# A change to a kernel

A Trainium2 kernel in raw Bass. Each change is traced through the code before it is run; then its result is given, and at the end why.

## The inputs

From the reference program:

~~~python
D_MODEL = 1024
BATCH = 1
SEQ = 512
DEPTH = 2
GRID_W = 64
CTX_LEN = 256
EPS = 1e-6
F_GROUPS = 4
F_GROUP_DIM = D_MODEL // 16
F_WIDTH = F_GROUPS * F_GROUP_DIM
M_HEADS = 4
M_HEAD_DIM = 3 * D_MODEL // 32
M_WIDTH = M_HEADS * M_HEAD_DIM
M_CHUNK = 64
K_CONV = 5
A_HEADS = 4
A_NOPE = 64
A_ROPE = 32
A_V = 3 * D_MODEL // 32
A_WIDTH = A_HEADS * A_V
Q_LORA = D_MODEL // 4
KV_LORA = D_MODEL // 8
Q_BLOCK = 128
ROPE_THETA = 10000.0
MLP_HIDDEN = 4 * D_MODEL
IN_WIDTHS = (F_WIDTH, M_WIDTH, M_WIDTH, M_WIDTH, M_WIDTH, 4 * M_HEADS, Q_LORA, KV_LORA, A_ROPE)
IN_WIDTH = F_WIDTH + 4 * M_WIDTH + 4 * M_HEADS + Q_LORA + KV_LORA + A_ROPE
MIX_WIDTH = F_WIDTH + M_WIDTH + A_WIDTH
HEAD_DIM = 64
A_Q_HEADS = 8
A_KV_HEADS = 2
B_GROUPS = ((128, 1), (512, 4), (2048, 16))
B_HEADS = 4
N_B = len(B_GROUPS)
D_FF = 4 * D_MODEL
A_Q_W = A_Q_HEADS * HEAD_DIM
A_KV_W = A_KV_HEADS * HEAD_DIM
B_W = B_HEADS * HEAD_DIM
IN_W = sum(IN_SIZES)
_drawn_inputs = setup_inputs
def setup_inputs(seed=0):
    out = dict(first_inputs(seed))
    for name, value in second_inputs(seed + 1).items():
        if name != "x":
            out[name + "_2"] = value
    return out
def setup_inputs(seed=0):
    import zlib
    import numpy as np
    out = dict(_drawn_inputs(seed))
    spreads = {}
    factors = {'g_norm1': 8.0,
     'g_norm2': 4.667,
     'g_mlstm': 8.0,
     'g_q_norm': 8.0,
     'g_kv_norm': 8.0,
     'g_final': 3.007,
     'g_mix_2': 4.308,
     'q_norm_a_2': 8.0,
     'k_norm_a_2': 8.0,
     'q_norm_b_2': 8.0,
     'k_norm_b_2': 8.0}
    for name, (base, spread) in spreads.items():
        noise = np.random.default_rng([zlib.crc32(name.encode()), seed]).standard_normal(out[name].shape)
        drawn = base * np.exp(spread * noise) if base else spread * noise
        out[name] = __import__('jax').numpy.asarray(drawn.astype(out[name].dtype))
    for name, factor in factors.items():
        out[name] = (out[name] * factor).astype(out[name].dtype)
    return out
~~~

## The kernel

This version passes the check below. Parts that the changes do not touch are left out, as marked.

~~~python
from contextlib import ExitStack, contextmanager
import concourse.bass as bass
from concourse import mybir
P = 128
D = 1024
KC = D // P
S = 512
C = 256
T_ALL = S + C
NT = S // P
NTC = T_ALL // P
EPS = 1e-6
MH, MD = 4, 96
NOPE, ROPE, AV = 64, 32, 96
# ... lines 15 to 17 left out
TILE = 2048
# ... lines 19 to 21 left out
PCOLS = 128
NEG = -1e30
PB, PG1, PG2, PGQ, PGKV, PBI, PBF, PCONV, PGM = 0, 48, 56, 64, 66, 67, 68, 69, 109
PQA, PKA, PQB = 64, 65, 66
# ... lines 26 to 31 stand in the diff
F32R = mybir.dt.float32r
ALU = mybir.AluOpType
ACT = mybir.ActivationFunctionType
AX = mybir.AxisListType
class Tally:
    def __init__(self, engine, name, per_pass):
        self.e, self.name, self.per_pass = engine, name, per_pass
        self.count, self.frames, self.tile, self.path = {}, [], 0, ()
    def _value(self, key):
        value = self.count.get(key, 0)
        for i, per in self.frames:
            if per.get(key):
                value = value + i * per[key]
        return value
    def next(self, key, k=1):
        self.count[key] = self.count.get(key, 0) + k
        return self._value(key)
    def now(self, key, more=0):
        return self._value(key) + more
    @contextmanager
    def loop(self, n, name):
        where = (self.name, *self.path, name)
        per = self.per_pass.get(where, {})
        start = dict(self.count)
        tile = self.tile
        with self.e.Fori(0, n) as i:
            self.frames.append((i, per))
            self.path = (*self.path, name)
            yield i
            self.path = self.path[:-1]
            self.frames.pop()
        assert (self.tile - tile) % 2 == 0, where
        step = {k: v - start.get(k, 0) for k, v in self.count.items() if v != start.get(k, 0)}
        assert per in ({}, step), where
        self.per_pass[where] = step
        for k, v in step.items():
            self.count[k] += (n - 1) * v
def segments(n):
    return [(0, S)] if n == S else [(0, S), (S, n)]
def program(nc, io, per_pass):
    with ExitStack() as ctx:
        def sb(name, shape, dt=F32):
            return ctx.enter_context(nc.sbuf_tensor(name, shape, dt))
        def sem(name):
            return ctx.enter_context(nc.semaphore(name))
# ... lines 77 to 83 left out
        raw = [sb(f"raw{i}", [P, TILE]) for i in range(2)]
        arena = sb("arena", [P, ARENA])
        ident = sb("ident", [P, P])
        ones = sb("ones", [P, P])
        prm = sb("prm", [P, PCOLS])
        cact = sb("cact", [P, 4, KC, 2])
        mod = sb("mod", [P, 48, 2])
        gain = sb("gain", [P, 2, KC, 2])
        gfin = sb("gfin", [P, KC])
        eps = sb("eps", [P, 1])
        small = sb("small", [P, 80])
        mxg = sb("mxg", [P, 32])
        pp = [ctx.enter_context(nc.psum_tensor(f"pair{i}", [P, PAIR_COLS], F32)) for i in range(4)]
# ... lines 97 to 100 left out
        def area(off, *shape, parts=P):
            n = 1
            for s in shape:
                n *= s
            assert off + n <= ARENA, (off, shape)
            v = arena[0:parts, off:off + n]
            if len(shape) == 2:
                v = v.rearrange("p (a b) -> p a b", b=shape[1])
            if len(shape) == 3:
                v = v.rearrange("p (a b c) -> p a b c", b=shape[1], c=shape[2])
            return v
        raw_in = [sem(f"raw_in{i}") for i in range(2)]
        w_hi_done = sem("w_hi_done")
        w_lo_done = sem("w_lo_done")
# ... lines 115 to 117 left out
        pair_free = [sem(f"pair_free{i}") for i in range(4)]
        phase = sem("phase_done")
        phase_seen = sem("phase_seen")
# ... lines 121 to 123 left out
        const_in = {n: sem(f"const_in_{n}") for n in ("start", "fourier", "mla", "gqa", "dilated", "prm")}
        mod_in = [sem(f"mod_in{i}") for i in range(MOD_FIRST)]
        mod_used = sem("mod_used")
        act_dve = sem("act_dve")
# ... lines 128 to 130 left out
        dve_pe = sem("dve_pe")
# ... lines 132 to 149 left out
        head_w = sem("head_weights_in")
        out_done = sem("out_done")
        x_in = sem("x_in")
        x_done = sem("x_chunk_final")
# ... lines 154 to 159 stand in the diff
        maxt_sb = sem("max_rows_in_sbuf")
        st_ready = sem("scores_t_ready")
        st_probs = sem("probs_t_in_sbuf")
        st_used = sem("probs_t_used")
        st_free = sem("outputs_read")
        dl_scores = sem("dilated_scores")
        dl_unit_free = sem("dilated_unit_free")
        dl_max = sem("dilated_maxima")
        dl_shift = sem("dilated_shift_ready")
        dl_masked = sem("dilated_scores_masked")
# ... lines 170 to 180 stand in the diff
        n_r = area(3 * T_ALL, T_ALL)
        n_t = [area((4 + i) * T_ALL, T_ALL) for i in range(2)]
        n_f = [area((6 + i) * T_ALL, T_ALL) for i in range(2)]
        m_r = [area((8 + i) * T_ALL, T_ALL) for i in range(2)]
# ... lines 185 to 191 left out
        g_negm = area(0, T_ALL, parts=36)
# ... lines 193 to 259 left out
        d_y = [x[:, 2 * i:2 * i + 2, S:T_ALL] for i in range(2)]
        d_sum, d_res = x[:, 4:6, S:T_ALL], x[:, 6:8, S:T_ALL]
        d_mx = [mxg[:, 8 * i:8 * i + 8].rearrange("p (a b) -> p a b", b=2) for i in range(3)]
        gate = [area(i * KC * S, KC, S) for i in range(2)]
# ... lines 264 to 269 stand in the diff
        c_ss = small[:, 56:62]
        c_rr = small[:, 62:68]
        def head_units(n_q, q, k, v, scale, dv, chunks_ctx, p, pt, y):
            out = []
            for i in range(n_q):
# ... lines 275 to 277 left out
                out.append(dict(
                    s=[(q[:, i * P:(i + 1) * P], k[:, a:b], a, b) for a, b in keys], lo=lo, hi=hi, scale=scale,
# ... lines 280 to 314 left out
        def dil_mask(n):
            at, k = ((0, 448), (448, 448), (896, P), (896 + P, P))[n]
# ... lines 317 to 334 left out
        def decay_parts(j, d, ctx_q):
            cols, diag = spans(j, d, ctx_q)
            out = []
            for lo, hi in cols:
                if diag is None or not lo <= diag < hi:
                    out.append((negm_b[d], lo, hi))
                    continue
# ... lines 342 to 344 left out
                if diag + P < hi:
                    out.append((negm_b[d], diag + P, hi))
            return out
        S_PAIR = (1, 0, 1, 0, 1, 0)
# ... lines 349 to 367 stand in the diff
            sp.dma_start(io["out"], x[:, :, 0:S]).then_inc(out_done, 16)
            sp.wait_ge(out_done, 16)
        @block.tensor
        def _(pe):
            t = Tally(pe, "pe", per_pass)
            pe.sem_inc(tile_used, 2)
            pe.sem_inc(mod_used, MOD_FIRST)
            pe.sem_inc(pv_done, 2)
            pe.sem_inc(st_used, 3)
            pe.sem_inc(dl_used, 3)
            def barrier():
                pe.drain().then_inc(phase, 1)
                pe.wait_ge(phase, t.next(phase, 4))
                pe.sem_inc(phase_seen, 1)
            def take_pair(p):
                pe.wait_ge(pair_free[p], t.next(pair_free[p]))
            def pair_read(p):
                pe.wait_ge(pair_free[p], t.now(pair_free[p], 1))
            def tile():
                slot = t.tile % 2
                t.tile += 1
                pe.wait_ge(w_lo_done, t.next("w_pe") + 2)
# ... lines 390 to 392 left out
            def feature_job(w, kc, rows, c0, m, width, rhs, n, p, signal, k_wait=None):
# ... lines 394 to 403 left out
            def plain_job(p, parts, signal):
                take_pair(p)
                for out, a, b, first, last in parts:
                    mm = pe.matmul(out, a, b, start=first, stop=last)
                mm.then_inc(signal, 1)
            U, H = (u_hi, u_lo), (h_hi, h_lo)
            def token_job(w, c0, m, width, toks, p, signal):
                take_pair(p)
                for at, tok in toks:
                    for k in range(KC):
                        for i, (a, b) in enumerate(passes(H, w)):
# ... lines 415 to 447 stand in the diff
                j = 0
                for _ in range(tiles):
                    w = tile()
# ... lines 451 to 453 left out
                    for c in range(per_tile):
                        feature_job(w, kc, rows, c * P, P, c_wide, U, n, j % 2,
                                    tile_used if c == per_tile - 1 else job_dve)
                        j += 1
            def mlp_group(n, layer, i, first_group):
# ... lines 459 to 463 left out
                for half in range(2):
                    w = tile()
                    for c in range(4):
                        first = (lambda k: pe.wait_ge(hid_lo, t.next(hid_lo) + 2)) if half == 0 and c == 0 else None
                        feature_job(w, 4, P, c * P, P, 512, U, n, c % 2, tile_used if c == 3 else job_dve, first)
# ... lines 469 to 475 stand in the diff
                    mlp_group(n, layer, i + 1, False)
                mlp_group(n, layer, HID // GRP - 1, False)
            def fourier(n):
                w = tile()
                for c in range(2):
                    feature_job(w, KC, P, c * P, P, 256, H, n, c, tile_used if c else job_act,
# ... lines 482 to 487 stand in the diff
                    tok = slice(i * P, (i + 1) * P)
                    plain_job(i % 2, [(pp[i % 2][:, c * 256:(c + 1) * 256], f_pf[:, c, tok], f_b, True, True)
                                      for c in range(2)], job_dve)
                pair_read(0)
                pair_read(1)
                for c in range(2):
                    cols = [slice(c * 256 + a * P, c * 256 + (a + 1) * P) for a in range(2)]
                    parts = [(pp[c][:, 0:S], f_v[:, i, cols[a]], f_c[:, a, i, :], i + a == 0, i == NT - 1 and a == 1)
                             for i in range(NT) for a in range(2)]
                    if n > S:
                        parts += [(pp[c][:, S:n], f_v[:, NT + i, cols[a]], f_cc[:, a, i, :], i + a == 0, i + a == 2)
                                  for i in range(2) for a in range(2)]
                    plain_job(c, parts, job_act)
                out_proj(2, P, n, 1, 8, 1024)
            def mlstm(n):
# ... lines 503 to 512 left out
                pe.wait_ge(dve_pe, t.next(dve_pe))
# ... lines 514 to 523 left out
                def turn_output():
                    pe.wait_ge(dve_pe, t.next(dve_pe))
# ... lines 526 to 530 left out
                for h in range(MH):
                    for d in range(2):
                        pe.wait_ge(dve_pe, t.next(dve_pe))
# ... lines 534 to 541 left out
                    pe.wait_ge(dve_pe, t.next(dve_pe, 2))
                    def scores(j):
                        p = S_PAIR[j]
                        key = slice(258 + j * P, 258 + (j + 1) * P) if j < NT else slice((j - NT) * P, (j - NT + 1) * P)
                        parts = [(pp[p][:, 0:S], co[1][:, key], co[0][:, 258:258 + S], True, True)]
# ... lines 547 to 550 left out
                    for j in range(NTC):
# ... lines 552 to 555 left out
                        for d in range(2):
                            pe.wait_ge(weighted, t.next(weighted))
                            for lo, hi in spans(j, d, ctx_q)[0]:
                                for at in range(lo, hi, P):
                                    i = at // P
                                    col = i * 97 if i < NT else S + (i - NT) * 97
                                    first = j == i == 0 or j == i == NT
# ... lines 563 to 568 left out
                pe.wait_ge(dve_pe, t.next(dve_pe))
                out_proj(MH, MD, n, 2, 4, 512)
            def attend(units):
                m = len(units)
                for k in steps(units):
# ... lines 574 to 588 left out
                    if 0 <= k - 3 < m:
                        u = units[k - 3]
                        pe.wait_ge(y_done, t.next(y_done))
                        if u["yt"]:
                            width, col = u["yt"]
# ... lines 594 to 604 left out
            def mla(n):
# ... lines 606 to 620 left out
                for h in range(MH):
# ... lines 622 to 629 left out
                    for i in range(NTC):
                        at = i * AV if i < 3 else S + (i - 3) * AV
# ... lines 632 to 727 left out
            def dilated():
# ... lines 729 to 736 left out
                def scores(n, b, by_key):
# ... lines 738 to 742 left out
                    first = True
                    for at, width, c, w in dil_blocks(n):
                        for fixed, window in ((hi[0], hi[1]), (lo[0], hi[1]), (hi[0], lo[1])):
                            for hh in range(2):
                                rows = slice(64 * hh, 64 * hh + 64)
# ... lines 748 to 750 left out
                            first = False
# ... lines 752 to 757 left out
                def turn(b):
                    pe.wait_ge(dl_max, t.next(dl_max))
                    take_unit(b)
                    for a in range(2):
                        for c in range(NT):
                            mm = pe.transpose(dil_unit(b)[0:2, a, c * P:(c + 1) * P], d_mx[a][:, c, :], ident[:])
                    mm.then_inc(dl_scores, 1)
                def by_key(n, b):
# ... lines 766 to 769 left out
                    parts = [(at, width, d_nat[:, w]) for at, width, _, w in dil_blocks(n)] if n < 2 else [(0, S, d_res)]
                    for at, width, shift in parts:
                        for hh in range(2):
                            rows = slice(64 * hh, 64 * hh + 2)
# ... lines 774 to 867 left out
                    for c in range(2):
                        feature_job(w, KC, P, c * P, P, 256, H, S, c, tile_used if c else job_dve)
            barrier()
            first_mod()
# ... lines 872 to 877 stand in the diff
                norm(n)
                mlp(n, layer)
            norm(S)
            for layer in range(2, 4):
                norm(S)
# ... lines 883 to 885 left out
                norm(S)
# ... lines 887 to 889 left out
        def _(act):
            t = Tally(act, "act", per_pass)
            for p in range(4):
                act.sem_inc(pair_free[p], 1)
            act.sem_inc(st_probs, 2)
            def barrier():
                act.drain().then_inc(phase, 1)
                act.wait_ge(phase, t.next(phase, 4))
                act.sem_inc(phase_seen, 1)
            def finish(ins, *signals):
                ins.then_inc(own_act, 1)
                act.wait_ge(own_act, t.next(own_act))
                for s in signals:
                    act.sem_inc(s, 1)
            def split():
                slot = t.tile % 2
                t.tile += 1
                act.wait_ge(raw_in[slot], t.next(raw_in[slot], 16))
                act.wait_ge(tile_used, t.next("split"))
                act.activation(w_hi[slot][:], raw[slot][:], ACT.Copy).then_inc(w_hi_done, 1)
            def job(last=False):
                if last:
                    act.wait_ge(tile_used, t.now("split", 1))
                else:
                    act.wait_ge(job_act, t.next(job_act))
            def rsqrt_mean(out, psum, width, p, to=act_dve):
                finish(act.activation(out, psum, ACT.Ln, bias=eps[0:out.shape[0], 0:1], scale=1.0 / width),
                       *([pair_free[p]] if p is not None else []))
# ... lines 918 to 936 stand in the diff
                act.activation(n_sq[j % 2][:, 0:n], x[:, j, 0:n], ACT.Square).then_inc(act_dve, 1)
            def norm(n, which=None, fresh=False, early=None):
                if fresh:
                    for j in range(KC):
                        square(j, n)
                barrier()
                if early:
                    early()
                job()
                if which is None:
                    rsqrt_mean(n_r[:, 0:n], pp[0][:, 0:n], D, 0)
                    return
                finish(act.activation(n_r[:, 0:n], pp[0][:, 0:n], ACT.Ln, bias=eps[:, 0:1], scale=1.0 / D), pair_free[0])
                finish(act.activation(n_r[:, 0:n], n_r[:, 0:n], ACT.Exp, scale=-0.5), act_dve, act_pool)
                for j in range(KC):
                    if j % 2:
                        act.wait_ge(dve_act, t.next(dve_act))
                    else:
                        act.wait_ge(t_even, t.next(t_even))
                    for s, (a, b) in enumerate(segments(n)):
                        ins = act.activation(h_hi[:, j, a:b], n_t[j % 2][:, a:b], ACT.Identity,
                                             bias=mod[:, 24 * which + j, s:s + 1], scale=gain[:, which, j, s:s + 1])
                    ins.then_inc(act_dve, 1)
            def mlp(n, layer):
# ... lines 961 to 982 left out
                if layer < 3:
                    act.dma_start(prm[:], io["prm"][layer + 1]).then_inc(const_in["prm"], 16)
# ... lines 985 to 990 left out
            def fourier_constants():
                act.dma_start(arena[:, 8 * T_ALL:8 * T_ALL + F_CONST], io["fconst"]).then_inc(const_in["fourier"], 16)
            def fourier(n):
                split()
                for c in range(2):
                    job(last=c == 1)
                    act.activation(f_pf[:, c, 0:n], pp[c][:, 0:n], ACT.Copy).then_inc(pair_free[c], 1)
                for c in range(2):
                    job()
                    act.activation(u_hi[:, c, 0:n], pp[c][:, 0:n], ACT.Copy).then_inc(act_dve, 1)
                split()
            def mlstm(n):
# ... lines 1003 to 1014 left out
                act.activation(ga, ga, ACT.Ln, bias=ones[0:36, 0:1]).then_inc(act_dve, 1)
                for v in range(2):
                    split()
                    for i in range(3):
# ... lines 1019 to 1021 left out
                        act.activation(va[:, 2 * i:2 * i + 2, 2 * v:2 * v + 2, 0:MD], src, ACT.Copy)\
                           .then_inc(pair_free[p], 1)
                job()
                act.activation(emc.rearrange("p a b -> p (a b)"), pp[1][:, 0:NTC * 36], ACT.Exp).then_inc(pair_free[1], 1)
# ... lines 1026 to 1032 left out
                def normalise():
                    act.wait_ge(dve_act, t.next(dve_act))
                    act.activation(hsq[:, 0:nt, :], hh0[:, 0:nt, :], ACT.Square).then_inc(act_dve, 1)
                    act.wait_ge(dve_act, t.next(dve_act))
                    rsqrt_mean(c_rr[:, 0:nt], c_ss[:, 0:nt], MD, None)
                def output(h):
                    act.wait_ge(dve_act, t.next(dve_act))
                    act.activation(u_hi[0:MD, h, 0:n], yf[:, 0:n], ACT.Copy).then_inc(act_dve, 1)
                project()
                for h in range(MH):
# ... lines 1043 to 1048 left out
                    for a in range(2):
                        act.wait_ge(dve_act, t.next(dve_act))
                        act.activation(ce[a][:, 0:770], co[a][:, 0:770], ACT.Sigmoid).then_inc(act_dve, 1)
# ... lines 1052 to 1134 left out
            def gqa():
# ... lines 1136 to 1162 left out
                act.activation(g_nm[64:72, :], bank(2)[0:8, :], ACT.Copy, scale=-1.0).then_inc(maxt_sb, 1)
                def sums(j):
                    act.wait_ge(st_used, t.now("st_base") + 4 * (j + 1) + 3)
                    act.activation(g_sum[0:64, :], bank(4 + 2 * (j % 2))[64:128, :], ACT.Copy)
                    act.activation(g_sum[64:128, :], bank(5 + 2 * (j % 2))[0:64, :], ACT.Copy).then_inc(act_dve, 1)
                def high(j):
                    act.wait_ge(dve_act, t.next(dve_act))
                    act.activation(u6_hi[:, j, :], g_y[j % 2], ACT.Copy).then_inc(act_dve, 1)
# ... lines 1171 to 1182 left out
            def dilated():
                barrier()
                act.dma_start(arena[:, 0:B0], io["brope"][1]).then_inc(const_in["dilated"], 16)
                act.dma_start(d_mask, io["mask"]).then_inc(const_in["dilated"], 16)
# ... lines 1187 to 1191 left out
                def values(g, i):
# ... lines 1193 to 1197 left out
                    ins.then_inc(pair_free[i], 1)
                def shifts():
                    act.wait_ge(dve_act, t.next(dve_act))
                    act.activation(d_nat[64:66, :], d_nat[0:2, :], ACT.Copy)
                    act.activation(d_res[64:66], d_res[0:2], ACT.Copy).then_inc(dl_shift, 1)
                def probs(pr, n, b):
# ... lines 1204 to 1206 left out
                    finish(act.activation(d_p[(4 * pr + n) % 3][:, :, 0:k], dil_unit(b)[:, :, 0:k], ACT.Exp,
                                          scale=64 ** -0.5),
                           dl_probs, *((pair_free[2], pair_free[3]) if b else (dl_unit_free,)))
                def sums():
                    act.wait_ge(dl_used, t.next(dl_used, 4) + 3)
                    act.activation(d_sum[0:64], halves(bank(6)[64:128, :]), ACT.Copy)
                    act.activation(d_sum[64:128], halves(bank(7)[0:64, :]), ACT.Copy).then_inc(act_dve, 1)
                def high(pr):
                    act.activation(halves(u6_hi[:, 4 + pr, :]), d_y[pr], ACT.Copy).then_inc(act_dve, 1)
# ... lines 1216 to 1248 left out
            def gates():
                barrier()
                for i in range(8):
                    split()
                    for c in range(2):
                        job(last=c == 1)
                        act.activation(gate[i // 4][:, 2 * (i % 4) + c, :], pp[c][:, 0:S], ACT.Sigmoid)\
                           .then_inc(pair_free[c], 1)
                exp_table()
                barrier()
                for i in range(4):
                    split()
                    for c in range(2):
                        act.wait_ge(dve_act, t.next(dve_act))
                        act.activation(h_hi[:, 2 * i + c, 0:S], mx_f[2 * c], ACT.Copy).then_inc(act_dve, 1)
                barrier()
                for i in range(4):
                    split()
# ... lines 1267 to 1282 stand in the diff
                norm(n, 1)
                mlp(n, layer)
            norm(S)
            for layer in range(2, 4):
                norm(S, 0, fresh=layer == 2)
# ... lines 1288 to 1290 left out
                norm(S, 1)
# ... lines 1292 to 1294 left out
        def _(dve):
            t = Tally(dve, "dve", per_pass)
            dve.sem_inc(w_lo_done, 2)
            dve.sem_inc(sq_free, 2)
            dve.sem_inc(decay_free, 2)
            dve.sem_inc(num_free, 1)
            dve.sem_inc(yt_free, 1)
            dve.sem_inc(rope_done, 2)
            dve.sem_inc(max_done, 2)
            dve.sem_inc(st_free, 2)
            dve.sem_inc(dl_unit_free, 1)
            dve.sem_inc(dl_out_free, 1)
            dve.sem_inc(mod_folded, MOD_RING)
            def barrier():
                dve.drain().then_inc(phase, 1)
                dve.wait_ge(phase, t.next(phase, 4))
                dve.sem_inc(phase_seen, 1)
            def finish(ins, *signals):
                ins.then_inc(own_dve, 1)
                dve.wait_ge(own_dve, t.next(own_dve))
                for s in signals:
                    dve.sem_inc(s, 1)
            def split():
                slot = t.tile % 2
# ... lines 1319 to 1321 left out
                dve.tensor_tensor(w_lo[slot][:], raw[slot][:], w_hi[slot][:].bitcast(F32), ALU.subtract)\
                   .then_inc(w_lo_done, 1)
            def job(last=False):
                if last:
                    dve.wait_ge(tile_used, t.now("split", 1))
                else:
                    dve.wait_ge(job_dve, t.next(job_dve))
            def heard(k=1):
                dve.wait_ge(act_dve, t.next(act_dve, k))
            def residual(j, n, p, which, squares=False):
# ... lines 1332 to 1334 left out
                if not squares:
                    ins.then_inc(pair_free[p], 1)
# ... lines 1337 to 1342 left out
            def add_square(j, n):
                heard()
                if j == 0:
                    ins = dve.tensor_copy(n_acc[:, 0:n], n_sq[0][:, 0:n])
                else:
                    ins = dve.tensor_tensor(n_acc[:, 0:n], n_acc[:, 0:n], n_sq[j % 2][:, 0:n], ALU.add)
                finish(ins, sq_free, *([dve_pe] if j == KC - 1 else []))
# ... lines 1350 to 1357 left out
            def fold(layer, s, w, sums, vectors, signal):
                dve.wait_ge(mod_in[s], t.next(mod_in[s], 16))
                dve.sem_inc(phase_seen, 1)
                for k in range(KC):
                    for v in range(vectors):
                        out, c = sums[:, v, :], cact[:, layer, k, v:v + 1]
                        if k == 0:
                            ins = dve.tensor_scalar(out, w[:, k, :], c, None, ALU.mult)
                        else:
                            ins = dve.scalar_tensor_tensor(out, w[:, k, :], c, out, ALU.mult, ALU.add)
# ... lines 1368 to 1397 stand in the diff
                    for j in range(KC):
                        finish(dve.scalar_tensor_tensor(x[:, j, 0:n], x[:, j, 0:n], gfin[:, j:j + 1], n_r[:, 0:n],
                                                        ALU.mult, ALU.mult), x_done)
                    return
                def scaled(j):
                    finish(dve.tensor_tensor(n_t[j % 2][:, 0:n], x[:, j, 0:n], n_r[:, 0:n], ALU.mult), dve_act)
                scaled(1)
                for j in range(KC):
                    if j % 2 == 0:
                        dve.wait_ge(t_even, t.next(t_even))
                        if j:
                            scaled(j + 1)
                    for s, (a, b) in enumerate(segments(n)):
                        ins = dve.tensor_scalar(n_f[j % 2][:, a:b], n_t[j % 2][:, a:b], gain[:, which, j, s:s + 1],
                                                mod[:, 24 * which + j, s:s + 1], ALU.mult, ALU.add)
                    finish(ins)
                    heard()
                    dve.tensor_tensor(h_lo[:, j, 0:n], n_f[j % 2][:, 0:n], H32[:, j, 0:n], ALU.subtract)\
                       .then_inc(h_ready, 1)
            def mlp(n, layer):
                def ring_fold(s):
                    if layer < 3:
                        dve.wait_ge(mod_used, t.next(mod_used) + MOD_FIRST - MOD_RING)
# ... lines 1421 to 1434 left out
                            job(last=c == 3)
                            residual(4 * half + c, n, c % 2, 1, last and layer < 3)
                group(False)
                with t.loop(HID // GRP - 2, f"mlp{layer}"):
# ... lines 1439 to 1447 stand in the diff
                for c in range(2):
                    heard()
                    dve.tensor_tensor(u_lo[:, c, 0:n], pp[c][:, 0:n], U32[:, c, 0:n], ALU.subtract)\
                       .then_inc(pair_free[c], 1)
                out_proj(n, 1, 8)
            def mlstm(n):
# ... lines 1454 to 1478 left out
                ins.then_inc(dve_pe, 1)
                split()
                job()
                dve.tensor_copy(ac.rearrange("p a b -> p (a b)"), pp[0][:, 0:NTC * 36]).then_inc(pair_free[0], 1)
# ... lines 1483 to 1487 left out
                def normalise(h):
# ... lines 1489 to 1510 left out
                    dve.tensor_tensor(hh0[:, 0:nt, :], hh0[:, 0:nt, :],
                                      c_rr[:, 0:nt].unsqueeze(2).to_broadcast([P, nt, MD]), ALU.mult).then_inc(dve_pe, 1)
# ... lines 1513 to 1520 left out
                for h in range(MH):
                    for d in range(2):
                        row = 32 * d + h
                        dve.tensor_scalar(nms[d], g_negm, ident[0:36, row:row + 1], None, ALU.mult).then_inc(dve_pe, 1)
# ... lines 1525 to 1559 left out
                    dve.wait_ge(pv_done, t.now(pv_done, 2))
# ... lines 1561 to 1580 left out
                        dve.tensor_scalar(nbc[:, c:c + 1], mxc[:, c:c + 1], -u["scale"], None, ALU.mult)\
# ... lines 1582 to 1739 left out
            def gates():
# ... lines 1741 to 1744 left out
                for i in range(4):
                    split()
                    for c in range(2):
# ... lines 1748 to 1750 left out
                        dve.tensor_tensor(a, pp[c][:, 0:S], gate[0][:, j, :], ALU.mult)
                        finish(dve.tensor_tensor(b, pp[c][:, S:2 * S], gate[1][:, j, :], ALU.mult), pair_free[c])
                        finish(dve.tensor_tensor(a, a, b, ALU.add), dve_act)
                        heard()
                        dve.tensor_tensor(h_lo[:, j, 0:S], a, H32[:, j, 0:S], ALU.subtract)
                barrier()
                for i in range(4):
                    split()
                    for c in range(2):
# ... lines 1760 to 1772 stand in the diff
                norm(n, 1)
                mlp(n, layer)
            norm(S)
            for layer in range(2, 4):
                norm(S, 0, fresh=layer == 2)
# ... lines 1778 to 1780 left out
                norm(S, 1)
# ... lines 1782 to 1784 left out
        def _(pool):
            t = Tally(pool, "pool", per_pass)
            pool.sem_inc(hid_full, 2)
            pool.sem_inc(hid_lo, 2)
            def barrier():
                pool.drain().then_inc(phase, 1)
                pool.wait_ge(phase, t.next(phase, 4))
                pool.sem_inc(phase_seen, 1)
            def norm(n):
                barrier()
                pool.wait_ge(act_pool, t.next(act_pool))
                for j in range(0, KC, 2):
                    if j:
                        pool.wait_ge(h_ready, t.next(h_ready, 2) - 1)
                    pool.tensor_tensor(n_t[0][:, 0:n], x[:, j, 0:n], n_r[:, 0:n], ALU.mult).then_inc(t_even, 1)
                t.next(h_ready, 2)
# ... lines 1801 to 1835 left out
            def rope_cos(count, qg, qc):
                for i in range(count):
                    pool.wait_ge(act_pool, t.next(act_pool))
                    pool.wait_ge(rope_done, t.next(rope_done))
                    pool.tensor_tensor(qc[i % 2], qg[i % 2], b_cos, ALU.mult).then_inc(pool_dve, 1)
# ... lines 1841 to 1851 left out
            for layer in range(2, 4):
# ... lines 1853 to 1855 left out
                pool.wait_ge(const_in["gqa"], t.next("gqa", 16))
                rope_cos(5, g_qg, g_qc)
                barrier()
                pool.wait_ge(const_in["dilated"], t.next("dilated", 32))
# ... lines 1860 to 1881 left out
def _weights(a):
    import numpy as np
    tiles = []
# ... lines 1885 to 1947 left out
def _constants():
# ... lines 1949 to 1960 left out
    parts = []
# ... lines 1962 to 1967 left out
    row, col = np.arange(S) // 64, np.arange(S) % 64
# ... lines 1969 to 1998 left out
def _pack(a):
# ... lines 2000 to 2008 left out
    prm = np.zeros((4, P, PCOLS), f4)
    cv = np.zeros((4, P, KC, 2), f4)
    modw = np.zeros((4 * MODT, P, KC * 256), f4)
    headw = np.zeros((2 * MH, P, HEADW), f4)
    for l in range(4):
        first = l < 2
# ... lines 2015 to 2038 left out
        else:
            prm[l, :, PQA] = np.tile(a["q_norm_a_2"][i], 2)
            prm[l, :, PKA] = np.tile(a["k_norm_a_2"][i], 2)
            for g in range(3):
                prm[l, :, PQB + 2 * g] = np.tile(a["q_norm_b_2"][i, g], 2)
                prm[l, :, PQB + 2 * g + 1] = np.tile(a["k_norm_b_2"][i, g], 2)
    out.update(prm=prm, cv=np.ascontiguousarray(cv.transpose(1, 0, 2, 3).reshape(P, -1)), modw=modw, headw=headw)
    return out
_OUT = (P, KC, S)
def build(nc, arrays, per_pass):
    io = {k: nc.dram_tensor(f"in_{k}_dram", v.shape, F32, kind="ExternalInput").ap() for k, v in arrays.items()}
    io["out"] = nc.dram_tensor("out_dram", _OUT, F32, kind="ExternalOutput").ap()
# ... lines 2051 to 2063 left out
~~~

## The check

Each version is built for the chip and then run in the instruction-level simulator with its race detector on. The run must end, and the outputs must be finite and agree with the reference within bounds. A version can fail by a data race, a semaphore race, a deadlock, NaN or inf, wrong values, a read of memory that it has not written, or a refusal by the build. The simulator fills memory that was never written with NaN and refuses most reads of bytes that still belong to an earlier tile.

## Change 1, to the kernel above

~~~diff
--- before.py
+++ after.py
@@ -26,6 +26,7 @@
 MODT = 24
 MASK_COLS = 2 * 448 + 2 * P
 MOD_FIRST, MOD_RING = 6, 3
+MOD_EARLY, MOD_NORM, MOD_FOLD = 14, 4, 6
 ARENA = 15360
 N_PHASES = 1 + 2 * 5 + 1 + 2 * 6 + 1
 F32 = mybir.dt.float32
@@ -154,6 +155,10 @@
         h_ready = sem("h_chunk_ready")
         t_even = sem("x_scaled_even")
         mod_folded = sem("mod_folded")
+        fold_done = sem("first_fold_done")
+        fold_used = sem("first_fold_used")
+        rows_in = sem("mod_rows_in_sbuf")
+        rows_turned = sem("mod_rows_turned")
         max_scores = sem("max_scores_ready")
         max_done = sem("max_reduced")
         maxt = sem("max_transposed")
@@ -170,11 +175,11 @@
         dl_probs = sem("dilated_probs_in_sbuf")
         dl_used = sem("dilated_probs_used")
         dl_out_free = sem("dilated_outputs_read")
-        mod_first = [area(i * KC * 256, KC, 256) for i in range(MOD_FIRST)]
+        mod_first = [area(3 * T_ALL + i * KC * 256, KC, 256) for i in range(5)]
         mod_ring = [area(12 * T_ALL + i * KC * 256, KC, 256) for i in range(MOD_RING)]
-        cvec = area(MOD_FIRST * KC * 256, 4, KC, 2)
-        cexp = area(MOD_FIRST * KC * 256 + 4 * KC * 2, 4, KC, 2)
-        fold_first = [area(MOD_FIRST * KC * 256 + 8 * KC * 2 + i * S, 2, 256) for i in range(MOD_FIRST // 2)]
+        M0 = 3 * T_ALL + 5 * KC * 256
+        rows_first, rows_last = area(M0, 1024, parts=2), area(M0 + 1024, 512, parts=2)
+        fold_first = [area(M0 + 1024 + i * S, 2, 256) for i in range(2)]
         fold_ring = [area(4 * T_ALL + i * S, 2, 256) for i in range(MOD_RING)]
         n_sq = [area(i * T_ALL, T_ALL) for i in range(2)]
         n_acc = area(2 * T_ALL, T_ALL)
@@ -264,6 +269,7 @@
         mx_f = [area(2 * KC * S + i * S, S) for i in range(4)]
         mxc, nbc, rsc, rrc = (small[:, i * 8:(i + 1) * 8] for i in range(4))
         g_mx = mxg[:].rearrange("p (a b) -> p a b", b=8)
+        cvec = small[:, 0:64].rearrange("p (a b c) -> p a b c", b=KC, c=2)
         c_den = small[:, 32:38]
         c_mx = small[:, 38:44]
         c_rd = [small[:, 44:50], small[:, 50:56]]
@@ -349,19 +355,30 @@
         @block.sync
         def _(sp):
             t = Tally(sp, "sp", per_pass)
-            sp.dma_start(x[:].rearrange("p a b -> p (a b)"), io["xt"]).then_inc(x_in, 16)
-            with t.loop(MODT // MOD_FIRST, "mod") as i:
-                for s in range(MOD_FIRST):
-                    used = t.next(mod_used)
-                    if s % 2 == 0:
-                        sp.wait_ge(mod_used, used)
-                        sp.dma_start(mod_first[s].rearrange("p a b -> p (a b)"), io["modw"][i * MOD_FIRST + s])\
-                          .then_inc(mod_in[s], 16)
+            def mod_tile(ti, slot):
+                sp.dma_start(mod_first[slot].rearrange("p a b -> p (a b)"), io["modw"][ti]).then_inc(mod_in[slot], 16)
+            for ti in range(MOD_EARLY):
+                if ti == 3:
+                    sp.dma_start(x[:].rearrange("p a b -> p (a b)"), io["xt"]).then_inc(x_in, 16)
+                if ti >= 3:
+                    sp.wait_ge(mod_used, MOD_FIRST + ti - 2)
+                mod_tile(ti, ti % 3)
             n_tiles = io["wt"].shape[0]
-            with t.loop(n_tiles // 2, "tiles") as i:
+            for slot in range(2):
+                sp.wait_ge(w_lo_done, t.next(w_lo_done))
+                sp.dma_start(raw[slot][:], io["wt"][slot]).then_inc(raw_in[slot], 16)
+            sp.wait_ge(mod_used, MOD_FIRST + 12)
+            mod_tile(14, 2)
+            sp.wait_ge(fold_done, MOD_FOLD - 1)
+            mod_tile(15, 3)
+            sp.wait_ge(fold_done, MOD_FOLD)
+            mod_tile(16, 4)
+            sp.wait_ge(mod_used, MOD_FIRST + 15)
+            mod_tile(17, 2)
+            with t.loop(n_tiles // 2 - 1, "tiles") as i:
                 for slot in range(2):
                     sp.wait_ge(w_lo_done, t.next(w_lo_done))
-                    sp.dma_start(raw[slot][:], io["wt"][i * 2 + slot]).then_inc(raw_in[slot], 16)
+                    sp.dma_start(raw[slot][:], io["wt"][i * 2 + (2 + slot)]).then_inc(raw_in[slot], 16)
             for slot in range(2):
                 sp.wait_ge(raw_in[slot], 16 * (n_tiles // 2))
             sp.wait_ge(phase, N_PHASES * 4)
@@ -415,33 +432,55 @@
                             mm = pe.matmul(pp[p][:, at:at + m], a[:, k, tok], b[:, k * width + c0:k * width + c0 + m],
                                            start=(k == 0 and i == 0), stop=(k == KC - 1 and i == 2))
                 mm.then_inc(signal, 1)
-            def mod_column(tiles, i, at):
-                return pp[3][:, bass.ds(i * (4 * tiles) + (S + at), 2)]
             def folded_products(tiles, i, s, sums, vectors):
                 for c in range(2):
                     for v in range(vectors):
                         out = pp[3][:, bass.ds(i * (4 * tiles) + (S + s * 4 + c * 2 + v), 3 - vectors)]
                         mm = pe.matmul(out, sums[:, v, c * P:(c + 1) * P], ones[:, 0:3 - vectors], start=True, stop=True)
-                mm.then_inc(mod_used, 1)
+                return mm
             def first_mod():
                 pe.wait_ge(dve_pe, t.next(dve_pe))
-                pe.sem_inc(phase_seen, 1)
-                with t.loop(MODT // MOD_FIRST, "mod") as i:
-                    for s in range(MOD_FIRST):
-                        if s % 2:
-                            pe.wait_ge(dve_pe, t.next(dve_pe))
-                            folded_products(MOD_FIRST, i, s, fold_first[s // 2], 2)
-                            continue
-                        pe.wait_ge(mod_in[s], t.next(mod_in[s], 16))
-                        for c in range(2):
-                            for k in range(KC):
-                                mm = pe.matmul(mod_column(MOD_FIRST, i, s * 4 + c * 2), mod_first[s][:, k, c * P:(c + 1) * P],
-                                               cact[:, 0, k, :], start=(k == 0), stop=(k == KC - 1))
-                        mm.then_inc(mod_used, 1)
+                rows = (pp[0], pp[1], pp[0], pp[2])
+                def folded(f):
+                    pe.wait_ge(fold_done, f + 1)
+                    for c in range(2):
+                        for v in range(2):
+                            at = S + (MODT - MOD_FOLD + f) * 4 + c * 2 + v
+                            mm = pe.matmul(pp[3][:, at:at + 1], fold_first[f % 2][:, v, c * P:(c + 1) * P], ones[:, 0:1],
+                                           start=True, stop=True)
+                    mm.then_inc(fold_used, 1)
+                for ti in range(MOD_EARLY):
+                    if ti % 4 == 0:
+                        take_pair((0, 1, 0, 2)[ti // 4])
+                    mod_row(ti, ti % 3, rows[ti // 4][0:2, ti % 4 * 256:(ti % 4 + 1) * 256])
+                    if ti in (5, 9):
+                        turn(ti // 4 - 1, rows_first, 8)
+                    if ti in (3, 5, 7, 9, 11, 13):
+                        folded((ti - 3) // 2)
+                turn(2, rows_first, 8)
+                for slot in (3, 4):
+                    t.next(mod_in[slot], 16 * (MOD_FOLD // 2))
+            def mod_row(ti, slot, out):
+                pe.wait_ge(mod_in[slot], t.next(mod_in[slot], 16))
+                for k in range(KC):
+                    mm = pe.matmul(out, cact[:, 0, k, :], mod_first[slot][:, k, :], start=(k == 0), stop=(k == KC - 1))
+                mm.then_inc(mod_used, 1)
+            def turn(g, rows, blocks):
+                pe.wait_ge(rows_in, t.next(rows_in))
+                for c in range(blocks):
+                    at = S + 16 * g + 2 * c
+                    mm = pe.transpose(pp[3][:, at:at + 2], rows[:, c * P:(c + 1) * P], ident[0:2, 0:2])
+                mm.then_inc(rows_turned, 1)
             def norm(n):
                 barrier()
                 pe.wait_ge(dve_pe, t.next(dve_pe))
                 plain_job(0, [(pp[0][:, a:b], ones[:], n_acc[:, a:b], True, True) for a, b in segments(n)], job_act)
+            def norm_mod():
+                take_pair(3)
+                for ti in range(14, 18):
+                    out = pp[2][0:2, ti % 4 * 256:(ti % 4 + 1) * 256] if ti < 16 else \
+                        pp[3][0:2, (ti - 16) * 256:(ti - 15) * 256]
+                    mod_row(ti, (2, 3, 4, 2)[ti - 14], out)
             def h_wait(k):
                 pe.wait_ge(h_ready, t.next(h_ready))
             def out_proj(kc, rows, n, tiles, per_tile, c_wide):
@@ -469,7 +508,7 @@
                 if layer < 3:
                     for s in range(MOD_RING):
                         pe.wait_ge(mod_folded, t.next(mod_folded) + MOD_RING)
-                        folded_products(MOD_RING, i, s, fold_ring[s], 2 if layer == 0 else 1)
+                        folded_products(MOD_RING, i, s, fold_ring[s], 2 if layer == 0 else 1).then_inc(mod_used, 1)
             def mlp(n, layer):
                 mlp_group(n, layer, 0, True)
                 with t.loop(HID // GRP - 2, f"mlp{layer}") as i:
@@ -482,6 +521,9 @@
                                 None if c else h_wait)
                 pair_read(0)
                 pair_read(1)
+                if n > S:
+                    turn(3, rows_first, 8)
+                    turn(4, rows_last, 4)
                 pe.wait_ge(const_in["fourier"], t.next("fourier", 16))
                 nt = n // P
                 for i in range(nt):
@@ -872,6 +914,8 @@
             for layer in range(2):
                 n = T_ALL if layer == 0 else S
                 norm(T_ALL)
+                if layer == 0:
+                    norm_mod()
                 fourier(n)
                 mlstm(n)
                 mla(n)
@@ -918,19 +962,44 @@
                 act.activation(out, out, ACT.Exp, scale=-0.5).then_inc(to, 1)
             def exp_table():
                 act.preload_act_table_set("natural_log_exp_and_others")
-            def load_mod(layer, slots, i, s):
-                act.dma_start(slots[s].rearrange("p a b -> p (a b)"),
-                              io["modw"][i * len(slots) + (layer * MODT + s)]).then_inc(mod_in[s], 16)
+            def load_mod(layer, slots, i, s, slot=None):
+                slot = s if slot is None else slot
+                act.dma_start(slots[slot].rearrange("p a b -> p (a b)"),
+                              io["modw"][i * len(slots) + (layer * MODT + s)]).then_inc(mod_in[slot], 16)
             def first_mod():
                 act.dma_start(prm[:], io["prm"][0]).then_inc(const_in["prm"], 16)
                 act.wait_ge(const_in["start"], 48)
-                act.activation(cexp, cvec, ACT.Exp, scale=-1.0).then_inc(act_dve, 1)
-                with t.loop(MODT // MOD_FIRST, "mod") as i:
-                    for s in range(MOD_FIRST):
-                        used = t.next(mod_used)
-                        if s % 2:
-                            act.wait_ge(mod_used, used)
-                            load_mod(0, mod_first, i, s)
+                for f in range(2):
+                    load_mod(0, mod_first, 0, 18 + f, 3 + f)
+                act.activation(cact[:], cvec, ACT.Exp, scale=-1.0).then_inc(act_dve, 1)
+                def more(f):
+                    act.wait_ge(fold_done, f - 1)
+                    load_mod(0, mod_first, 0, 18 + f, 3 + f % 2)
+                def rows(g, p):
+                    act.wait_ge(mod_used, MOD_FIRST + 4 * (g + 1))
+                    act.wait_ge(rows_turned, g)
+                    finish(act.activation(rows_first, pp[p][0:2, :], ACT.Copy), pair_free[p], rows_in)
+                more(2)
+                square(0, T_ALL)
+                square(1, T_ALL)
+                rows(0, 0)
+                more(3)
+                square(2, T_ALL)
+                square(3, T_ALL)
+                rows(1, 1)
+                square(4, T_ALL)
+                square(5, T_ALL)
+                more(4)
+                square(6, T_ALL)
+                square(7, T_ALL)
+                more(5)
+                rows(2, 0)
+            def late_rows():
+                act.wait_ge(mod_used, MOD_FIRST + 18)
+                fourier_constants()
+                act.wait_ge(rows_turned, 3)
+                finish(act.activation(rows_first, pp[2][0:2, :], ACT.Copy), pair_free[2], rows_in)
+                finish(act.activation(rows_last, pp[3][0:2, 0:S], ACT.Copy), pair_free[3], rows_in)
             def square(j, n):
                 act.wait_ge(x_done, t.next(x_done))
                 act.wait_ge(sq_free, t.next(sq_free))
@@ -1267,16 +1336,17 @@
                     square(2 * i, S)
                     square(2 * i + 1, S)
             exp_table()
+            act.dma_start(small[:, 0:64], io["cv"]).then_inc(const_in["start"], 16)
             act.dma_start(ident[:], io["ident"]).then_inc(const_in["start"], 16)
             act.dma_start(gfin[:], io["gfin"]).then_inc(const_in["start"], 16)
-            act.dma_start(cvec.rearrange("p a b c -> p (a b c)"), io["cv"]).then_inc(const_in["start"], 16)
-            act.wait_ge(x_in, 16)
             barrier()
             first_mod()
             split()
             for layer in range(2):
                 n = T_ALL if layer == 0 else S
-                norm(T_ALL, 0, fresh=layer == 0, early=fourier_constants)
+                norm(T_ALL, 0, early=fourier_constants if layer else None)
+                if layer == 0:
+                    late_rows()
                 fourier(n)
                 mlstm(n)
                 mla(n, layer)
@@ -1368,30 +1438,47 @@
                     finish(ins, *([signal] if k == KC - 1 else []))
             def first_mod():
                 heard()
-                finish(dve.tensor_scalar(cexp, cexp, 1.0, None, ALU.add))
-                finish(dve.reciprocal(cexp, cexp))
-                finish(dve.tensor_tensor(cact[:], cvec, cexp, ALU.mult), dve_pe)
-                with t.loop(MODT // MOD_FIRST, "mod"):
-                    for s in range(1, MOD_FIRST, 2):
-                        fold(0, s, mod_first[s], fold_first[s // 2], 2, dve_pe)
-                for s in range(0, MOD_FIRST, 2):
-                    t.next(mod_in[s], 16 * (MODT // MOD_FIRST))
-                set_mod(MODT)
-            def set_mod(tiles):
+                finish(dve.tensor_scalar(cact[:], cact[:], 1.0, None, ALU.add))
+                finish(dve.reciprocal(cact[:], cact[:]))
+                finish(dve.tensor_tensor(cact[:], cact[:], cvec, ALU.mult), dve_pe)
+                def first_fold(f):
+                    if f >= 2:
+                        dve.wait_ge(fold_used, f - 1)
+                    fold(0, 3 + f % 2, mod_first[3 + f % 2], fold_first[f % 2], 2, fold_done)
+                first_fold(0)
+                dve.wait_ge(x_in, 16)
+                dve.sem_inc(x_done, KC)
+                first_fold(1)
+                for j in range(4):
+                    add_square(j, T_ALL)
+                first_fold(2)
+                first_fold(3)
+                for j in range(4, KC):
+                    add_square(j, T_ALL)
+                first_fold(4)
+                first_fold(5)
+                for s, k in ((0, 5), (1, 5), (2, 6)):
+                    t.next(mod_in[s], 16 * k)
+                t.next(mod_used, MOD_EARLY + MOD_NORM)
                 dve.wait_ge(const_in["prm"], t.next("prm", 16))
-                dve.wait_ge(mod_used, t.next(mod_used, tiles) + MOD_FIRST)
-                finish(dve.tensor_tensor(mod[:], pp[3][:, S:S + 96].rearrange("p (a b) -> p a b", b=2),
-                                         prm[:, PB:PB + 48].unsqueeze(2).to_broadcast([P, 48, 2]), ALU.add))
-                for which, col in ((0, PG1), (1, PG2)):
-                    dve.scalar_tensor_tensor(gain[:, which], mod[:, 24 * which + 8:24 * which + 16, :], 1.0,
-                                             prm[:, col:col + 8].unsqueeze(2).to_broadcast([P, 8, 2]), ALU.add, ALU.mult)
+                dve.wait_ge(rows_turned, 3)
+                set_half(0, PG1)
+            def set_half(which, col):
+                at = 24 * which
+                finish(dve.tensor_tensor(mod[:, at:at + 24, :],
+                                         pp[3][:, S + 48 * which:S + 48 * which + 48].rearrange("p (a b) -> p a b", b=2),
+                                         prm[:, PB + at:PB + at + 24].unsqueeze(2).to_broadcast([P, 24, 2]), ALU.add))
+                dve.scalar_tensor_tensor(gain[:, which], mod[:, at + 8:at + 16, :], 1.0,
+                                         prm[:, col:col + 8].unsqueeze(2).to_broadcast([P, 8, 2]), ALU.add, ALU.mult)
+            def set_mod():
+                dve.wait_ge(const_in["prm"], t.next("prm", 16))
+                dve.wait_ge(mod_used, t.now(mod_used) + MOD_FIRST)
+                set_half(0, PG1)
+                set_half(1, PG2)
             def norm(n, which=None, fresh=False):
                 if fresh:
                     for j in range(KC):
-                        if which == 0 and t.count.get("first", 0) == 0:
-                            dve.sem_inc(x_done, 1)
                         add_square(j, n)
-                    t.count["first"] = 1
                 barrier()
                 heard()
                 if which is None:
@@ -1439,9 +1526,13 @@
                     group(False)
                 group(True)
                 if layer < 3:
-                    set_mod(0)
+                    set_mod()
             def fourier(n):
                 split()
+                if n > S:
+                    dve.wait_ge(rows_turned, 5)
+                    dve.wait_ge(fold_used, MOD_FOLD)
+                    set_half(1, PG2)
                 for i in range(n // P):
                     job()
                     dve.tensor_copy(f_v[:, i, :], pp[i % 2][:, 0:512]).then_inc(pair_free[i % 2], 1)
@@ -1760,13 +1851,12 @@
                         job(last=c == 1)
                         residual(2 * i + c, S, c, 0, squares=True)
             dve.wait_ge(const_in["start"], 48)
-            dve.wait_ge(x_in, 16)
             barrier()
             first_mod()
             split()
             for layer in range(2):
                 n = T_ALL if layer == 0 else S
-                norm(T_ALL, 0, fresh=layer == 0)
+                norm(T_ALL, 0)
                 fourier(n)
                 mlstm(n)
                 mla(n)
~~~

### Trace

1. The hunks, in the diff's order.
 - Constants: MOD_EARLY 14, MOD_NORM 4, MOD_FOLD 6.
 - Semaphores added: fold_done, fold_used, rows_in, rows_turned.
 - Arena: five mod_first slots from 2304, rows_first, rows_last, two fold_first. cvec moves to small[:, 0:64].
 - SP: straight-line loads of tiles 0 to 17, the first two raw tiles pulled out, and a tiles loop shorter by one.
 - PE: mod_row makes [2,256] rows in pp[0], pp[1], pp[0], pp[2]; turn transposes them into pp[3]; folded; norm_mod; fourier gains turn(3) and turn(4).
 - ACT: loads tiles 18 to 23, copies rows, makes early squares, late_rows.
 - DVE: first_fold, early add_square, set_half, set_mod, waits in fourier.

2. Arena addresses in columns. Slots: 0 at 2304–4352, 1 to 6400, 2 to 8448, 3 to 10496, 4 to 12544. M0 = 12544. rows_first is 12544–13568, rows_last 13568–14080, fold_first 13568–14080 and 14080–14592, all below 15360. n_sq and n_acc end at 2304, so early squares touch no slot. n_r, n_t and n_f occupy 2304–6144, over slots 0 and 1. They are written after norm's barrier, which PE reaches only after tiles 12 and 13. Slots 2 to 4, live during norm, start at 6400.

3. Does rows_last overwrite fold_first[0] while it is live? `late_rows` waits for mod_used 24. PE increments that after tile 17, long after folded(4) at ti=11, and the Trainium skill's TensorE page states that matmuls complete in program order. Safe.

4. Slot reuse. Slots 0 to 2: tile ti waits for 6+ti-2, which means tile ti-3 was consumed (ti=3 waits for 7, ti=13 for 17). Tile 14 in slot 2 waits for 18, tile 11 consumed. Tile 17 waits for 21, tile 14 consumed. Slots 3 and 4: `more(f)` waits for fold_done f-1, the fold that last read the slot (f=2 for fold 0, f=5 for fold 3). Tile 15 waits for 5 (fold 4) and tile 16 for 6 (fold 5). fold signals only after its own_dve wait, so the reads have ended.

5. mod_in totals. Slot 0 has tiles 0,3,6,9,12 = 5; slot 1 has 5; slot 2 has 2,5,8,11,14,17 = 6. DVE advances by 5, 5, 6, matching the later ring. Slots 3 and 4 get three folded loads each, then one; PE skips 48 and waits for 64. No two loads share a slot's semaphore in flight: each next one follows consumption.

6. Pair accounting. pair_free starts at 1. PE takes pair 0 at ti=0 (1), pair 1 at ti=4 (1), pair 0 at ti=8 (2, after rows(0,0)), pair 2 at ti=12 (1). norm takes pair 0 at 3, after rows(2,0). norm_mod takes pair 3 at 1. late_rows frees 2 and 3. Takes and frees balance.

7. Can the three engines block in a ring? ACT: more(2) needs fold 0; squares 0 and 1 need x_done 8, set by DVE after x_in; rows(0) needs tile 3 consumed, which PE does before folded(0). Squares 2 and 3 need sq_free 3 and 4, supplied by add_square(0) and (1). DVE first_fold(2) needs fold_used 1 (ti=3). first_fold(3) needs fold_used 2 at ti=5, behind turn(0), whose rows_in came from rows(0). rows(1) needs tile 7 consumed, issued before folded(2). Square 6 needs add_square(4), behind first_fold(3), already free to run. At ti=9 turn(1) needs rows(1), and folded(3) needs fold 3. first_fold(4) needs folded(2) and load 22 from more(4); first_fold(5) needs folded(3) and load 23 from more(5). rows(2) needs tile 11 consumed, which precedes folded(4). No cycle.

8. SP order: raw tiles 0 and 1 need w_lo_done 1 and 2, both preset. The wait for 21 needs norm_mod's tile 14, which comes before any weight tile beyond 1 is required. In the loop w_lo_done continues at 3 and the index i*2+(2+slot) starts at 2; the last is n_tiles-1. raw_in totals stay n_tiles//2.

9. Fourier in layer 0. DVE splits, then waits for rows_turned 5. PE reaches turn(3) after pair_read(0) and (1), which ACT's f_pf copies supply; ACT reached them after late_rows, which needs only mod_used 24 and rows_turned 3. Nothing that DVE does after its wait for rows_turned 5 is needed before that point, so there is no deadlock.

10. Does each column of mod get the right value? Group g, block c lands at S+16g+2c. Tile t, block c needs S+4t+2c, and t=4g gives 16g. Groups 0 to 4 fill 0–72; folded tiles 18+f fill 72–96. set_half(0) reads 0–48, tiles 0 to 11, all turned at rows_turned 3. set_half(1) waits for 5 turns and 6 folds. Every byte is written before its read.

11. PSUM flags and banks. Two rows share a bank, but each group finishes before the next start, and clearing bits leaves data. ACT reads pp[0] while PE writes pp[1], pp[2] or bank 7. late_rows reads bank 6 before turn(3) writes bank 7. set_half(0) reads bank 7 after turn(2); PE's next step is the barrier. set_half(1) reads it before DVE releases the jobs PE later needs. No bank clash.

12. mod_used later: PE gave 18, DVE advances 18. The first ring fold waits for 22 against 24, the fourth for 25, after one product; set_mod then waits for the full count. folded_products returns mm and its caller increments. ACT no longer counts mod_used; its ring load lines are left out, so any use of that count there is unseen.

13. Operands. Matmul: cact [128,2] stationary, 256 moving columns, output within one bank. Transpose: [2,128] with ident[0:2,0:2] to [128,2]. ident reaches PE through DVE's wait for 48 and the barrier. cvec in small is read only in first_mod. act_dve: one exp plus eight squares against one heard plus eight.

14. fourier_constants now goes to 6144 onward after mod_used 24, so slots 2 to 4 are dead. f_b, f_c and f_cc as indexed sum to about 256+4096+1024 = 5376, ending near 11520, below rows_first. The address of f_pf is left out; over rows_first it would hurt turn(3).

15. Weighing: no printed line leads to a fault. The riskiest new access is the reuse of rows_first, closed by the rows_turned waits, with the unseen place of f_pf as the remaining doubt. The forecast is a pass.

Verdict before the run: it passes the check (chance of passing: 83 in 100).

### Result

The version passed the check. It also gave the right result on a Trainium2 chip.

## Why change 1 passed

A near version failed with a data race:

~~~text
RaceCondition: Single-core race (core 0)
READ(arena) without proper synchronization with prior op WRITE(arena) that updates mod_in3 to 64, but this READ only waited on mod_in3 >= 48. The prior op is SDMA packets on HWDGE queue of SP (qSPDynamicHW) engines 0,1,2,3,4,5,6,7,8,9,10,11,12,13,14,15 (#18 on engine 0).
Prior Instruction I-85 :  SP DMACopy wait:S[first_fold_done]>=5 out=[dt.float32@arena_set+8448:[[15360, 128], [1, 2048]]] in=[dt.float32@in_modw_dram_set+3932160:[[2048, 128], [1, 2048]]] queue=qSPDynamicHW mode=Copy oob_is_err=True cce_op=AluOpType.bypass single_packet=False ant_dge_precooked=True  update:S[mod_in3]+=16
[cut]
~~~

From that version to this one:

~~~diff
--- before.py
+++ after.py
@@ -459,4 +459,6 @@
                         folded((ti - 3) // 2)
                 turn(2, rows_first, 8)
+                for slot in (3, 4):
+                    t.next(mod_in[slot], 16 * (MOD_FOLD // 2))
             def mod_row(ti, slot, out):
                 pe.wait_ge(mod_in[slot], t.next(mod_in[slot], 16))
~~~

The easiest place to break is slot 3, which serves two consumers on one semaphore. DVE folds tiles 18, 20 and 22 from it, three loads that bring `mod_in[3]` to 48. SP then loads tile 15 into the same bytes and raises it to 64, and PE reads that tile in `norm_mod`.

PE never waits for the folded loads itself, so its own count must skip them: `t.next(mod_in[slot], 16 * (MOD_FOLD // 2))` adds 48. The `t.next(mod_in[slot], 16)` in `mod_row` then yields 64. Slot 4 does the same for tiles 19, 21, 23 and then 16.

The near version lacks the skip, so by the code PE's wait is for 16, already met by tile 18. The message's write is at column 8448, which is 2304 + 3 × 2048, and its source offset 3932160 is 15 × 262144: tile 15 into slot 3. The message says the read only waited for 48. That figure is likely what PE had learned through DVE's folds and `fold_done`. It does not name the read, which is likely the `mod_row` matmul of tile 15.

The deciding rule, that the wait must cover the load's own increment, comes from the message. The Trainium skill's DMA page agrees that data has landed only at the full count.

The trace in hindsight. The forecast was right. Step 5 decided it: "PE skips 48 and waits for 64" is the line the near version lacks. Recounted, no step's conclusion is false; only step 7 misstates a count, since squares 0 and 1 wait for `x_done` 1 and 2, which DVE's one increment of 8 covers. The result settles two doubts that rested on left-out lines: where `f_pf` lies against `rows_first` (step 14) and ACT's later use of `mod_used` (step 12). Neither causes a fault.

To carry over. When a DMA slot passes from one consuming engine to another on the same semaphore, recount the new consumer's wait from all earlier loads of that slot, including those it never read, and check that it equals the total after its own load.
